# A change to a kernel

A Trainium2 kernel in raw Bass. Each change is traced through the code before it is run; then its result is given, and at the end why.

## The inputs

From the reference program:

~~~python
D_MODEL = 1024
BATCH = 1
SEQ = 256
DEPTH = 1
HEAD_DIM = 64
ROPE_DIM = HEAD_DIM // 4
ROPE_THETA = 500000.0
DIFF_HEADS = 4
DIFF_V_DIM = 2 * HEAD_DIM
NSA_HEADS = 8
NSA_KV_HEADS = 2
NSA_GROUP = NSA_HEADS // NSA_KV_HEADS
N_BRANCH = 3
CMP_BLOCK = 32
CMP_STRIDE = 16
CMP_HIDDEN = 4 * HEAD_DIM
SEL_BLOCK = 64
SEL_TOP_N = 16
WINDOW = 512
D_FF = 2816
Q_BLOCK = 128
SEL_Q_CHUNK = 64
MIX_WIDTH = DIFF_HEADS * DIFF_V_DIM + NSA_HEADS * HEAD_DIM
IN_SIZES = (DIFF_HEADS * 2 * HEAD_DIM, DIFF_HEADS * 2 * HEAD_DIM, DIFF_HEADS * DIFF_V_DIM,
            NSA_HEADS * HEAD_DIM) + (NSA_KV_HEADS * HEAD_DIM,) * 6 + (NSA_HEADS * N_BRANCH,)
IN_WIDTH = sum(IN_SIZES)
EPS = 1e-6
NEG_INF = -1e30
FORCE_SCORE = 1e9
DEPTH_2 = 2
ATTN_HEADS = 16
ATTN_KV_HEADS = 4
ATTN_GROUP = ATTN_HEADS // ATTN_KV_HEADS
ATTN_HEAD_DIM = 64
ATTN_Q_DIM = ATTN_HEADS * ATTN_HEAD_DIM
ATTN_KV_DIM = ATTN_KV_HEADS * ATTN_HEAD_DIM
ATTN_IN_DIM = ATTN_Q_DIM + 2 * ATTN_KV_DIM
WINDOW_2 = 128
def setup_inputs(seed=0):
    out = dict(first_inputs(seed))
    for name, value in second_inputs(seed + 1).items():
        if name != "x":
            out[name + "_2"] = value
    return out
def setup_inputs(seed=0):
    import zlib
    import numpy as np
    out = dict(_drawn_inputs(seed))
    spreads = {}
    factors = {'lambda_k1': 8.0,
     'lambda_q2': 8.0,
     'cmp_pe_k': 8.0,
     'attn_q_gain_2': 7.648,
     'attn_k_gain_2': 8.0,
     'gdn_norm_2': 3.486,
     'ffn_conv_b_2': 5.572,
     'attn_sinks_2': 8.0}
    for name, (base, spread) in spreads.items():
        noise = np.random.default_rng([zlib.crc32(name.encode()), seed]).standard_normal(out[name].shape)
        drawn = base * np.exp(spread * noise) if base else spread * noise
        out[name] = jnp.asarray(drawn.astype(out[name].dtype))
    for name, factor in factors.items():
        out[name] = (out[name] * factor).astype(out[name].dtype)
    return out
~~~

## The kernel

This version passes the check below. Parts that the changes do not touch are left out, as marked.

~~~python
from contextlib import ExitStack
import numpy as _np
import concourse.bass as bass
from concourse import mybir
SEQ, D = 256, 1024
ITEM = 2048
EPS = 1e-6
NEG = -1e30
MIX_Q_ORDER = [0, 4, 1, 5, 2, 6, 3, 7]
ATT_Q_ORDER = [8 * p + 4 * a + j for p in range(2) for j in range(4) for a in range(2)]
ATT_HEADS = [4 * g + h for g in range(4) for h in (0, 2, 1, 3)]
LEVELS = [32, 64]
PARAMS = {"gains": 56, "subln": 1, "gdn_norm": 1, "gdn_conv": 128, "ffn_conv": 144, "ffn_bias": 48, "a_log": 16,
          "dt_bias": 16, "pe": 32, "w2k": 256, "w2v": 128, "lambdas": 256, "qk_gain": 128, "sinks": 16, "small": 448}
CONSTS = {"ident": 128, "causal": 128, "before": 128, "upto": 128, "after": 128, "blocks": 128,
# ... lines 16 to 19 left out
FIRST, N_ITEMS = {}, 0
for _name, _n in COUNTS:
    FIRST[_name] = N_ITEMS
    N_ITEMS += _n
FFNS = {"ff1": (22, False, 0), "ff2": (22, False, 22), "glu1": (24, True, 44), "glu2": (24, True, 68)}
TURNS = ["ff1", "mix_in", "mix_out", "ff2", "att_in", "att_out", "glu1", "gdn_qkv", "gdn_out0", "gdn_out1", "glu2"]
# ... lines 26 to 29 left out
def two_blocks(nc, ins, out):
# ... lines 31 to 33 left out
    with ctx:
        def sb(name, shape, dt=f32):
            return ctx.enter_context(nc.sbuf_tensor(name, shape, dt))
        def sem(name):
            return ctx.enter_context(nc.semaphore(name))
        raw = sb("raw", [128, 3, ITEM])
        w_hi = sb("w_hi", [128, 3, ITEM], f32r)
        w_lo = sb("w_lo", [128, 3, ITEM], f32r)
# ... lines 42 to 56 left out
        def columns(buffer, table, name):
            at = 0
            for n, width in table.items():
# ... lines 60 to 67 left out
        def spread(ap, n, axis=2):
            ap = ap.unsqueeze(axis)
            shape = list(ap.shape)
            shape[axis] = n
            return ap.broadcast_to(tuple(shape))
        ident = C("ident")
        gains = P("gains").rearrange("p (n k) -> p n k", k=8)
        bank = [ctx.enter_context(nc.psum_tensor(f"bank{i}", [128, 512], f32)) for i in range(8)]
        used = [0]
        def room(*shape):
            n = 1
            for s in shape:
# ... lines 80 to 84 left out
            if len(shape) == 1:
                return flat
            names = "abcd"[:len(shape)]
            sizes = {c: s for c, s in zip(names[1:], shape[1:])}
# ... lines 89 to 136 left out
        def small(*shape):
            n = 1
            for s in shape:
# ... lines 140 to 143 left out
            return flat if len(shape) == 1 else flat.rearrange("p (a b) -> p a b", b=shape[1])
# ... lines 145 to 183 left out
        rows_ready, turned, turned_hi, turned_lo = sem("rows_ready"), sem("turned"), sem("turned_hi"), sem("turned_lo")
# ... lines 185 to 196 left out
        expo_turned, expoT_ready, pv_done = sem("expo_turned"), sem("expoT_ready"), sem("pv_done")
# ... lines 198 to 236 left out
        GROUPS = {n: [(0, 4 * g, 4) for g in range(len(h) // 4)] + [(1, 2 * g, 2) for g in range(len(h) // 2)]
                  for n, h in HEADS.items()}
        GROUPS["mix_in"][6:10] = [(1, 0, 2), (1, 4, 2), (1, 2, 2), (1, 6, 2)]
        UNITS = {name: [n for n, (t, h0, _) in enumerate(groups) if name == "att_in" or h0 >= 4]
                 for name, groups in GROUPS.items()}
# ... lines 242 to 263 left out
        def turn(name):
            return 4 * TURNS.index(name)
        block = ctx.enter_context(nc.Block())
        def ffn_order(engine, name, tile, down):
            pairs, i0 = FFNS[name][0] // 2, FIRST[name]
# ... lines 269 to 284 left out
        def _(sp):
# ... lines 286 to 290 left out
            for s in range(3):
                sp.dma_start(raw[:, s, :], ins["weights"][s]).then_inc(slot_loaded[s], 16)
            sp.wait_ge(con_loaded, 16)
            sp.dma_start(con[:, 128:], ins["consts"][:, 128:]).then_inc(con_loaded, 16)
            with sp.Fori(1, N_ITEMS // 3) as r:
                for s in range(3):
                    sp.wait_ge(w_lo_done, 3 * r + s - 2)
                    item = ins["weights"][bass.ds(3 * r + s, 1), :, :]
                    sp.dma_start(raw[:, s, :], item.rearrange("a p n -> p (a n)")).then_inc(slot_loaded[s], 16)
            for i in range(N_ITEMS // 3 * 3, N_ITEMS):
                sp.wait_ge(w_lo_done, i - 2)
                sp.dma_start(raw[:, i % 3, :], ins["weights"][i]).then_inc(slot_loaded[i % 3], 16)
            for t in range(2):
                sp.wait_ge(x_ready, 2 * len(NORMS) + t - 1)
                sp.dma_start(out[128 * t:128 * t + 128, :], x[:, t, :]).then_inc(stored, 16)
            sp.wait_ge(stored, 32)
        @block.tensor
        def _(pe):
            def exact(to, w, left, start, stop, moving_w=False):
                w_parts, l_parts = w, left
                pairs = [(w_parts[0], l_parts[0]), (w_parts[0], l_parts[1]), (w_parts[1], l_parts[0])]
                for n, (a, b) in enumerate(pairs):
                    lhsT, rhs = (b, a) if moving_w else (a, b)
                    last = nc.tensor.matmul(to, lhsT, rhs, start=start and n == 0, stop=stop and n == 2)
                return last
            def weights(i, a, b):
                return w_hi[:, i % 3, a:b], w_lo[:, i % 3, a:b]
            def left(k, a=0, b=SEQ):
                if k >= 8:
                    return hT_hi[:, k - 8, a:b], hT_lo[:, k - 8, a:b]
                return aT_hi[:, k, a:b], aT_lo[:, k, a:b]
            def turn_rows(name, source):
                def turn(t, k):
                    to = turned_bank(name, k // 2)[:, 256 * (k % 2) + 128 * t:256 * (k % 2) + 128 * t + 128]
                    return nc.tensor.transpose(to, source[:, t, 128 * k:128 * k + 128], ident)
                if name in NORMS:
                    for t in range(2):
                        pe.wait_ge(rows_ready, 2 * NORMS.index(name) + t + 1)
                        for k in range(8):
                            last = turn(t, k)
                            if t == 1 and k % 2:
                                last.then_inc(turned, 1)
                    return
                pe.wait_ge(o_normed, 2 if name == "gdn_out0" else 3)
                for k in range(8):
                    if k == 4 and name == "gdn_out1":
                        pe.wait_ge(o_last, 1)
                    turn(0, k)
                    last = turn(1, k)
                    if k % 2:
                        last.then_inc(turned, 1)
            def ffn(name):
                n_tiles, conv, f0 = FFNS[name]
                turn_rows(name, xn)
                def tile(f, i, q):
                    pe.wait_ge(w_lo_done, i + 1 + 6 * q)
                    if f0 + f >= 4:
                        pe.wait_ge(hid_ready, f0 + f - 3 + 4 * q)
                    to = bank[4 + f % 4]
                    for part in range(2):
                        for k in range(8):
                            at = 1024 * part + 128 * k
                            if f == 0 and part == 0 and k % 2 == 0:
                                pe.wait_ge(turned_lo, turn(name) + k // 2 + 1)
                            last = exact(to[:, 256 * part:256 * part + 256], weights(i, at, at + 128), left(k),
                                         k == 0, k == 7)
                    last.then_inc(item_done, 1)
                def down(m, i, q):
                    pe.wait_ge(w_lo_done, i + 1 + 6 * q)
                    pe.wait_ge(hid_lo, f0 + 2 * m + 2 + 4 * q)
                    for y in range(4):
                        t, h = y // 2, y % 2
                        for j in range(2):
                            f = 2 * m + j
                            last = exact(bank[y][:, :], weights(i, 1024 * j + 512 * h, 1024 * j + 512 * h + 512),
                                         left(8 + f % 4, 128 * t, 128 * t + 128), f == 0, f == n_tiles - 1, True)
                        if f == n_tiles - 1 and y == 1:
                            last.then_inc(y_done, 1)
                    last.then_inc(item_done, 1)
                ffn_order(pe, name, tile, down)
            def first_use(i, kk, first):
                for name in ("mix_in", "att_in", "gdn_qkv"):
                    if i == FIRST[name] and first and kk % 2 == 0:
                        pe.wait_ge(turned_lo, turn(name) + kk // 2 + 1)
            def project_small(a, b):
                for kk in range(8):
                    last = exact(bank[7][0:b - a, 0:SEQ], (ws_hi[:, kk, a:b], ws_lo[:, kk, a:b]), left(kk),
                                 kk == 0, kk == 7)
                last.then_inc(small_product, 1)
            def turn_small(n, use):
                pe.wait_ge(small_copied, use + 1)
                for t in range(2):
                    last = nc.tensor.transpose(bank[7][:, 32 * t:32 * t + n], small_T[0:n, 128 * t:128 * t + 128],
# ... lines 384 to 404 stand in the diff
                before = HEAD_BANKS[layer][1]
                pe.wait_ge(heads_ready, before + b + 1)
                if b >= len(to):
                    pe.wait_ge(heads_copied, before + b + 1 - len(to))
                for j in range(2):
                    for t in range(2):
                        at = 128 * (2 * b + j)
                        last = nc.tensor.transpose(bank[to[b % len(to)]][:, 256 * j + 128 * t:256 * j + 128 * t + 128],
                                                   proj[:, t, at:at + 128], ident)
                last.then_inc(heads_turned, 1)
            def project_block(i, n, count_before):
                pe.wait_ge(w_lo_done, i + 1)
                if n >= 3:
                    pe.wait_ge(copied, count_before + n - 2)
                for t in range(2):
                    for kk in range(8):
                        first_use(i, kk, t == 0)
                        last = exact(bank[4 + n % 3][:, 256 * t:256 * t + 256],
                                     weights(i, 256 * kk, 256 * kk + 256), left(kk, 128 * t, 128 * t + 128),
                                     kk == 0, kk == 7, True)
                last.then_inc(item_done, 1)
            def attention(layer):
                groups, base, units, u_base = GROUPS[layer], GROUPS_BEFORE[layer], UNITS[layer], UNITS_BEFORE[layer]
                def scores(n):
                    t, h0, count = groups[n]
                    width = 512 // count
                    to = score_bank[n % 3]
                    if n >= 3:
                        pe.wait_ge(expo_ready, base + n - 2)
                    mask = 0 if t == 0 else (2 if layer == "att_in" else 1)
                    nc.tensor.matmul(to[:, :], ident_b[:, :], masks[:, mask, :], start=True, stop=False)
                    for c in range(count):
                        q, k, half_of, _, _, _ = HEADS[layer][h0 + c]
                        last = nc.tensor.matmul(to[:, width * c:width * c + width],
                                                heads[:, q, 128 * t:128 * t + 128],
                                                padded_key(layer, k, half_of)[:, 0:width],
                                                start=False, stop=c == count - 1)
                    last.then_inc(scores_ready, 1)
                def turn_expo(u):
                    n = units[u]
                    pe.wait_ge(expo_normed, base + n + 1)
                    if u >= 1:
                        pe.wait_ge(expoT_ready, u_base + u)
                    for b in range(4):
                        last = nc.tensor.transpose(bank[6][:, 128 * b:128 * b + 128],
                                                   expo[:, n % 3, 128 * b:128 * b + 128], ident)
                    last.then_inc(expo_turned, 1)
                def values(u):
                    t, h0, count = groups[units[u]]
                    pe.wait_ge(expoT_ready, u_base + u + 1)
                    if layer == "mix_in" and h0 < 8:
                        for c in range(count):
                            _, _, _, v, _, head = HEADS[layer][h0 + c]
                            for kt in range(t + 1):
                                s = 128 * ((t + 1) * c + kt)
                                last = nc.tensor.matmul(bank[t][:, 128 * head:128 * head + 128],
                                                        expoT[:, u % 2, s:s + 128], proj[:, kt, v:v + 128],
                                                        start=kt == 0, stop=kt == t)
                        last.then_inc(pv_done, 1)
                        return
                    pe.wait_ge(v_padded, 1 if layer == "mix_in" else 2)
                    starts = layer == "att_in"
                    ends = starts or (h0 >= 16 and t == 1)
                    for c in range(0, count, 2):
                        _, _, _, v, b, head = HEADS[layer][h0 + c]
                        v = (v - (1280 if layer == "att_in" else 2560)) // 64
                        side = 128 * (v % 2) + (0 if head % 2 else 64)
                        to = bank[b][:, :].rearrange("p (k c) -> p k c", k=2)[:, :, 128 * t:128 * t + 128]
                        both = expoT[:, u % 2, 512 // count * c:512 // count * (c + 2)]
                        both = both.rearrange("p (k a c) -> p k a c", k=2, c=128)
                        for kt in range(t + 1):
                            last = nc.tensor.matmul(to, v_pad[:, kt, v // 2, side:side + 128], both[:, :, kt, :],
                                                    start=starts and head % 2 == 0 and kt == 0,
                                                    stop=ends and head % 2 == 1 and kt == t)
                    last.then_inc(pv_done, 1)
                for n in range(3):
                    scores(n)
                u = 0
                for n in range(len(groups)):
                    if n == units[u]:
# ... lines 485 to 502 left out
            def mixer_projection():
                for p, b in enumerate(MIX_ORDER):
                    i = FIRST["mix_in"] + p
                    if b < 11:
                        project_block(i, projections(p), 0)
                    else:
# ... lines 509 to 511 left out
                        for k in range(8):
                            last = exact(bank[kv][0:30, 0:256], weights(i, 256 * k, 256 * k + 256),
# ... lines 514 to 583 left out
            def attention_projection():
                for p in range(6):
                    project_block(FIRST["att_in"] + p, p, 11)
# ... lines 587 to 592 left out
            def z_part(n):
                for c in range(z_chunks[0], z_chunks[0] + n):
                    i, t, kk = c // 16, c % 16 // 8, c % 8
                    if c % 16 == 0:
                        pe.wait_ge(w_lo_done, FIRST["gdn_z"] + i + 1)
# ... lines 598 to 601 left out
                    last = exact(bank[3 + 4 * (i % 2)][:, 256 * t:256 * t + 256],
                                 weights(FIRST["gdn_z"] + i, 256 * kk, 256 * kk + 256),
                                 left(kk, 128 * t, 128 * t + 128), kk == 0, kk == 7, True)
# ... lines 605 to 607 left out
            def convolved():
# ... lines 609 to 629 left out
                def block_args():
                    pe.wait_ge(g_qk_copied, 8)
                    pe.wait_ge(a_masks, 1)
                    for t in range(2):
                        to = bank[3 + 4 * t]
                        nc.tensor.matmul(to[:, :], ident_b[:, :], masks[:, 0, :], start=True, stop=False)
                        nc.tensor.matmul(to[:, :], C("blocks"), sums_diag.rearrange("p h c -> p (h c)")[:, 512 * t:512 * t + 512],
# ... lines 637 to 649 left out
                for k in range(16):
                    if k == 15:
                        block_args()
                    pe.wait_ge(w_lo_done, FIRST["gdn_qkv"] + k + 1)
                    if k >= 3:
                        pe.wait_ge(g_conv_ready, k - 2)
                    for n in range(2):
                        for kk in range(8):
                            at = 256 * kk + 128 * n
                            first_use(FIRST["gdn_qkv"] + k, kk, n == 0)
                            last = exact(bank[4 + k % 3][:, 256 * n:256 * n + 256],
                                         weights(FIRST["gdn_qkv"] + k, at, at + 128), left(kk), kk == 0, kk == 7)
# ... lines 662 to 806 left out
            turn_rows("gdn_out1", qkv[:, :, 3072:4096])
# ... lines 808 to 810 left out
        def _(act):
# ... lines 812 to 823 left out
            def turn_out(name, scale, banks=range(4)):
                hi = hT_hi if name == "gdn_out1" else aT_hi
# ... lines 826 to 849 left out
            def pre_norm(name):
# ... lines 851 to 857 left out
                split(FIRST[name] + 2)
# ... lines 859 to 888 left out
            def results_done(name, t):
                if t == 0:
                    act.wait_ge(y_done, RESULTS.index(name) + 1)
                else:
                    act.wait_ge(item_done, FIRST[name] + dict(COUNTS)[name])
# ... lines 894 to 920 left out
            def mixer_projection():
                for p, b in enumerate(MIX_ORDER):
                    i = FIRST["mix_in"] + p
# ... lines 924 to 947 left out
            def attention_projection():
                for p in range(6):
                    i = FIRST["att_in"] + p
# ... lines 951 to 1001 left out
            def convolved():
                taps = P("gdn_conv").rearrange("p (f t) -> p f t", t=4)
                for k in range(16):
                    if k == 15:
                        block_decays()
                    act.wait_ge(item_done, FIRST["gdn_qkv"] + k + 1)
# ... lines 1008 to 1014 left out
                    split(FIRST["gdn_qkv"] + k + 3)
# ... lines 1016 to 1060 left out
            def z_gate(i):
                act.wait_ge(item_done, FIRST["gdn_z"] + i + 1)
# ... lines 1063 to 1076 left out
            def delta(b):
# ... lines 1078 to 1091 left out
                for t in range(2):
                    act.wait_ge(r_new, 2 * b + t + 1)
                    nc.scalar.activation(decays[t], bank[2 + 4 * t][:, :], ACT.Copy).then_inc(r_new_copied, 1)
                    if t == 0:
                        act.wait_ge(r_state, b + 1)
                        nc.scalar.activation(inv[0], bank[0][:, :], ACT.Copy).then_inc(r_state_copied, 1)
                        if b in (2, 3):
                            split(FIRST["gdn_z"] + 6 + b)
                        if b == 0:
                            split(FIRST["gdn_z"] + 7)
# ... lines 1102 to 1122 left out
            splits(FIRST["mix_out"], 3)
# ... lines 1124 to 1130 left out
            splits(FIRST["att_out"], 3)
# ... lines 1132 to 1134 left out
            for i in range(4):
                split(FIRST["gdn_z"] + 3 + i)
# ... lines 1137 to 1145 left out
            turn_out("gdn_out1", lambda k: P("gdn_norm"))
            split(FIRST["gdn_z"] + 10)
            splits(FIRST["gdn_out"], 7)
            ffn("glu2")
        @block.gpsimd
        def _(pool):
# ... lines 1152 to 1165 left out
            def power(n, value, result):
                pool.wait_ge(variance_ready, n + 1)
                nc.gpsimd.tensor_tensor(result, value, half[:, 0:1].broadcast_to(result.shape), ALU.pow)\
# ... lines 1169 to 1185 left out
            def norm_heads():
                for p in range(5):
                    pool.wait_ge(head_sums, p + 1)
                    r = head_rstd[:, 8 * p:8 * p + 8]
                    link(nc.gpsimd.tensor_tensor(r, r, half[:, 0:1].broadcast_to(r.shape), ALU.pow))
# ... lines 1191 to 1193 left out
            def root_heads(b):
                pool.wait_ge(o_variance, b + 1)
                r = r16[:, :, 4 * b:4 * b + 4]
                nc.gpsimd.tensor_tensor(r, r, half[:, 0:1].unsqueeze(2).broadcast_to(r.shape), ALU.pow)\
# ... lines 1198 to 1231 left out
            for j in range(8):
                pool.wait_ge(g_variance, j + 1)
                r = qk_rstd[:, 4 * j:4 * j + 4]
                link(nc.gpsimd.tensor_tensor(r, r, half[:, 0:1].broadcast_to(r.shape), ALU.pow))
# ... lines 1236 to 1241 left out
            nc.gpsimd.tensor_copy(masks[:, 1, :].rearrange("p (h c) -> p h c", h=4), spread(C("after"), 4, 1))
# ... lines 1243 to 1257 left out
            for i in range(FIRST["gdn_z"] + 3, FIRST["gdn_z"] + 7):
# ... lines 1259 to 1262 left out
            def assemble(b, t, to, blocks):
                h = 16 * t + 4 * b
                return nc.gpsimd.tensor_tensor(to.rearrange("p (h q c) -> p h q c", h=4, q=4),
                                               spread(blocks[:, h:h + 4, :], 4, 2),
                                               spread(C("blocks").rearrange("p (q c) -> p q c", q=4), 4, 1), ALU.mult)
# ... lines 1268 to 1290 left out
        def _(dve):
# ... lines 1292 to 1307 left out
            def turn_out(name, scale, banks=range(4)):
                n = TURNS.index(name)
                hi, lo = (hT_hi, hT_lo) if name == "gdn_out1" else (aT_hi, aT_lo)
                for j in banks:
# ... lines 1312 to 1320 left out
                    last.then_inc(turned_lo, 1)
            def pre_norm(name):
# ... lines 1323 to 1334 left out
                split(FIRST[name] + 2)
# ... lines 1336 to 1361 left out
            def plain_sum(name):
                for t in range(2):
                    if t == 0:
                        dve.wait_ge(y_done, RESULTS.index(name) + 1)
                    else:
                        dve.wait_ge(item_done, FIRST[name] + dict(COUNTS)[name])
# ... lines 1368 to 1402 left out
            def rope(b, cos, sin):
# ... lines 1404 to 1406 left out
                parts = [rot[:, a, at:at + 64].rearrange("p (t h d) -> p t h d", t=2, d=8) for a in range(4)]
                cos, sin = spread(cos, 4, 2), spread(sin, 4, 2)
                for to, a, c in zip(parts, (x1, x2, x2, x1), (cos, sin, cos, sin)):
                    last = nc.vector.tensor_tensor(to, a, c, ALU.mult)
                link(last)
                nc.vector.tensor_tensor(x1, parts[0], parts[1], ALU.subtract)
                nc.vector.tensor_tensor(x2, parts[2], parts[3], ALU.add).then_inc(heads_ready, 1)
            def mixer_projection():
                table = C("rope").rearrange("p (f t c) -> p f t c", f=2, t=2)
                for p, b in enumerate(MIX_ORDER):
# ... lines 1417 to 1420 left out
                    split(FIRST["mix_in"] + p + 3)
# ... lines 1422 to 1447 left out
                    if p in (6, 8):
                        kv = (p - 6) // 2
                        dve.wait_ge(item_done, FIRST["mix_in"] + p + 1)
# ... lines 1451 to 1468 left out
            def attention_projection():
                for p in range(6):
# ... lines 1471 to 1482 left out
                    split(FIRST["att_in"] + p + 3)
# ... lines 1484 to 1586 left out
            def convolved():
                taps = P("gdn_conv").rearrange("p (f t) -> p f t", t=4)
                for k in range(16):
# ... lines 1590 to 1600 left out
                    split(FIRST["gdn_qkv"] + k + 3)
# ... lines 1602 to 1681 left out
            def delta(b):
# ... lines 1683 to 1734 left out
                if b == 0:
                    split(FIRST["gdn_z"] + 7)
                if b in (2, 3):
                    split(FIRST["gdn_z"] + 6 + b)
# ... lines 1739 to 1751 left out
                        nc.vector.tensor_copy(rows[:, :, 0, :], spread(C("before"), 2, 1))
# ... lines 1753 to 1760 left out
                for t in range(2):
                    last = nc.vector.tensor_scalar(ang[:, t, 0:8], C("inv_freq"), pos[:, t:t + 1], None, ALU.mult)
                link(last)
                link(nc.vector.tensor_scalar(trig[:, 3, :].rearrange("p (t c) -> p t c", t=2), ang[:, :, 0:8],
                                             0.15915494309189535, 12582912.0, ALU.mult, ALU.add))
                link(nc.vector.tensor_scalar(trig[:, 3, :], trig[:, 3, :], 12582912.0, None, ALU.subtract))
                rest = trig[:, 0, :]
                link(nc.vector.tensor_copy(rest.rearrange("p (t c) -> p t c", t=2), ang[:, :, 0:8]))
                for part in (6.28125, 0.0019350051879882812, 3.019916e-07):
                    link(nc.vector.scalar_tensor_tensor(rest, trig[:, 3, :], -part, rest, ALU.mult, ALU.add))
                nc.vector.tensor_scalar(rest, rest, 3.1415925, -3.1415925, ALU.min, ALU.max).then_inc(trig_args, 1)
                dve.wait_ge(lam_expo, 1)
                link(nc.vector.tensor_tensor(lam[:, 4:5], lam[:, 2:3], lam[:, 3:4], ALU.subtract))
                nc.vector.tensor_scalar(lam[:, 5:6], lam[:, 4:5], -1.0, -0.2, ALU.mult, ALU.add)
                dve.wait_ge(trig_done, 1)
                nc.vector.tensor_copy(cos_sin[:, 2:4, :].rearrange("p a b -> p (a b)"), trig[:, 1, :])
                link(nc.vector.tensor_tensor(trig[:, 3, :], trig[:, 2, :], trig[:, 2, :], ALU.mult))
                nc.vector.tensor_scalar(cos_sin[:, 0:2, :].rearrange("p a b -> p (a b)"), trig[:, 3, :], -2.0, 1.0,
                                        ALU.mult, ALU.add)
                link(nc.vector.tensor_scalar(neg_sinks, P("sinks"), -1.0, None, ALU.mult))
            dve.wait_ge(con_loaded, 16)
            dve.wait_ge(par_loaded, 32)
            ffn("ff1")
            post_norm("ff1", 0, 0.5)
            pre_norm("mix_in")
            mixer_projection()
            attention("mix_in")
            turn_out("mix_out", nsa_scale, range(2, 4))
            for i in range(FIRST["mix_out"], FIRST["mix_out"] + 3):
                split(i + 3)
            post_norm("mix_out", 1, 1.0)
            ffn("ff2")
            post_norm("ff2", 2, 0.5)
            pre_norm("att_in")
            attention_projection()
            attention("att_in")
            turn_out("att_out", lambda k: 1.0)
            for i in range(FIRST["att_out"], FIRST["att_out"] + 3):
                split(i + 3)
            plain_sum("att_out")
            ffn("glu1")
            plain_sum("glu1")
            pre_norm("gdn_qkv")
            convolved()
            solve_blocks()
            for b in range(4):
                delta(b)
            z_gate(7)
            out_variances(3)
            dve.wait_ge(o_rstd, 4)
            v = qkv[:, :, 3584:4096].rearrange("p t (h d) -> p t h d", h=4)
            link(nc.vector.tensor_tensor(v, v, spread(r16[:, :, 12:16], 128, 3), ALU.mult))
            for half_of in range(2):
                o = qkv[:, :, 3584 + 256 * half_of:3840 + 256 * half_of]
                last = nc.vector.tensor_tensor(o, o, z_silu[:, 6 + half_of, :].rearrange("p (t c) -> p t c", t=2), ALU.mult)
            last.then_inc(o_last, 1)
            turn_out("gdn_out0", lambda k: P("gdn_norm"))
            turn_out("gdn_out1", lambda k: P("gdn_norm"))
            split(FIRST["gdn_z"] + 10)
            for i in range(FIRST["gdn_out"], FIRST["gdn_out"] + 7):
                split(i + 3)
            plain_sum("gdn_out")
            ffn("glu2")
            plain_sum("glu2")
def _pack_columns(w, blocks):
    k = w.shape[0] // 128
    return w.reshape(k, 128, w.shape[1] // blocks, blocks).transpose(2, 1, 0, 3)
def _ffn_items(w_gate, w_up, w_down):
    gate = _pack_columns(w_gate, 128)
    up = _pack_columns(w_up, 128)
    n = gate.shape[0]
    tiles = [_np.stack([gate[f], up[f]], 1).reshape(128, ITEM) for f in range(n)]
    down = w_down.reshape(n // 2, 2, 128, D).transpose(0, 2, 1, 3).reshape(n // 2, 128, ITEM)
    order = [tiles[0], tiles[1]]
    for m in range(1, n // 2):
        order += [tiles[2 * m], tiles[2 * m + 1], down[m - 1]]
    return order + [down[n // 2 - 1]]
def _column_items(w):
    out = []
    for block in _pack_columns(w, 256):
# ... lines 1841 to 1846 stand in the diff
    return v.reshape(n, 128).T
def _stream(a):
    w = a["w_in"][0]
    cut = _np.split(w, _np.cumsum([512, 512, 512, 512] + [128] * 6), axis=1)
    dq, dk, dv, nq, kc, vc, ks, vs, kw, vw, gl = cut
    mix = _np.concatenate([dq, dk, _heads(nq, MIX_Q_ORDER), ks, kw, dv, kc, vc, vs, vw], 1)
    att = a["attn_w_in_2"][0]
    att = _np.concatenate([_heads(att[:, :1024], ATT_Q_ORDER), att[:, 1024:]], 1)
    gdn = a["gdn_w_in_2"][0]
    up0, up1 = a["ffn_w_up_2"]
# ... lines 1857 to 1867 stand in the diff
def _parameters(a, small):
    def rows(v):
        return _np.broadcast_to(v.reshape(1, -1), (128, v.size))
    def taps(w):
        return w.reshape(w.shape[0], -1, 128).transpose(2, 1, 0).reshape(128, -1)
    def pe(v):
        return v.reshape(16, 128).T
    gains = [a["ff1_norm_pre"][0], a["mix_norm_pre"][0], a["ff2_norm_pre"][0], a["mixer_norm_2"][0],
             a["ffn_norm_2"][0], a["mixer_norm_2"][1], a["ffn_norm_2"][1]]
    w2k = a["cmp_k_w2"][0].reshape(2, 128, 1, 64).transpose(1, 0, 2, 3)
    p = {
        "gains": _np.concatenate([_column(g, 8) for g in gains], 1),
        "subln": a["diff_subln"][0].reshape(128, 1),
        "gdn_norm": a["gdn_norm_2"][0].reshape(128, 1),
        "gdn_conv": taps(a["gdn_conv_2"][0]),
        "ffn_conv": _np.concatenate([taps(a["ffn_conv_2"][0]), taps(a["ffn_conv_2"][1])], 1),
        "ffn_bias": _np.concatenate([_column(a["ffn_conv_b_2"][0], 24), _column(a["ffn_conv_b_2"][1], 24)], 1),
        "a_log": rows(a["gdn_a_log_2"]),
        "dt_bias": rows(a["gdn_dt_bias_2"]),
        "pe": _np.concatenate([pe(a["cmp_pe_k"][0]), pe(a["cmp_pe_v"][0])], 1),
        "w2k": _np.broadcast_to(w2k, (128, 2, 2, 64)).reshape(128, 256),
        "w2v": a["cmp_v_w2"][0].reshape(2, 128, 64).transpose(1, 0, 2).reshape(128, 128),
        "lambdas": rows(_np.concatenate([a["lambda_q1"], a["lambda_k1"], a["lambda_q2"], a["lambda_k2"]], 1)),
        "qk_gain": rows(_np.concatenate([a["attn_q_gain_2"], a["attn_k_gain_2"]], 1)),
        "sinks": rows(a["attn_sinks_2"][0, ATT_HEADS]),
        "small": small,
    }
    assert list(p) == list(PARAMS) and all(p[n].shape == (128, PARAMS[n]) for n in p)
    return _np.concatenate(list(p.values()), 1)
def _constants():
    i, j = _np.arange(128)[:, None], _np.arange(128)[None, :]
    f = lambda m: m.astype(_np.float32)
    t = _np.arange(256).reshape(2, 128).T[:, :, None]
    valid = (_np.arange(16) < 15) & (_np.arange(16) * 16 + 31 <= t)
    inv = 500000.0 ** (-_np.arange(0, 16, 2, dtype=_np.float32) / 16)
    inv = inv.astype(_np.float32)
    angle = t.astype(_np.float32) * inv
    c = {
        "ident": f(i == j),
        "causal": NEG * f(j > i),
        "before": NEG * f(j <= i),
        "upto": f(i <= j),
        "after": NEG * f(j < i),
        "blocks": f(i // 32 == j // 32),
        "neg_eye": -f(i % 32 == j[:, 0:32]),
        "not_below": -NEG * f(j[:, 0:32] <= i % 32),
        "cmp_valid": f(valid).reshape(128, 32),
        "own_head": f(i // 16 == _np.array([2 * (h % 4) + h // 4 for h in range(8)])[None, :]),
        "spread": f((i == j % 16) & (i < 15)),
        "rope": _np.stack([_np.cos(angle), _np.sin(angle)], 1).reshape(128, 32),
        "inv_freq": _np.broadcast_to(inv, (128, 8)),
        "ones": _np.ones((128, 128)),
    }
    assert list(c) == list(CONSTS) and all(c[n].shape == (128, CONSTS[n]) for n in c)
    return _np.concatenate([v.astype(_np.float32) for v in c.values()], 1)
def kernel(**inputs):
    import concourse.bacc as _bacc
    from concourse.bass_utils import run_bass_kernel_spmd as _run
    a = {k: _np.asarray(v) for k, v in inputs.items()}
    stream, small = _stream(a)
    arrays = {
        "weights": stream,
        "params": _parameters(a, small),
        "consts": _constants(),
        "x": a["x"].reshape(SEQ, D),
        "post_gains": _np.concatenate([a["ff1_norm_post"], a["mix_norm_post"], a["ff2_norm_post"]], 0),
        "positions": a["positions_2"].reshape(2, 128).T,
    }
    arrays = {k: _np.ascontiguousarray(v) for k, v in arrays.items()}
    nc = _bacc.Bacc("TRN2", target_bir_lowering=False, num_devices=1)
    ins = {k: nc.dram_tensor(k, v.shape, mybir.dt.from_np(v.dtype), kind="ExternalInput").ap()
           for k, v in arrays.items()}
    out = nc.dram_tensor("out", (SEQ, D), mybir.dt.float32, kind="ExternalOutput").ap()
    two_blocks(nc, ins, out)
    r = _run(nc, [arrays], core_ids=[0])
    return r.results[0]["out"].reshape(1, SEQ, D)
~~~

## The check

Each version is built for the chip and then run in the instruction-level simulator with its race detector on. The run must end, and the outputs must be finite and agree with the reference within bounds. A version can fail by a data race, a semaphore race, a deadlock, NaN or inf, wrong values, a read of memory that it has not written, or a refusal by the build. The simulator fills memory that was never written with NaN and refuses most reads of bytes that still belong to an earlier tile.

## Change 1, to the kernel above

~~~diff
--- before.py
+++ after.py
@@ -384,21 +384,23 @@
                                                ident[0:n, 0:n])
                 last.then_inc(gates_ready, 1)
             def project_out(name, halves=1):
-                for c in range(4):
-                    for h in range(halves):
-                        i = FIRST[name] + halves * c + h
+                parts = 2 * halves
+                for h in range(2):
+                    for q in range(parts):
+                        i = FIRST[name] + parts * h + q
                         pe.wait_ge(w_lo_done, i + 1)
                         for t in range(2):
-                            for kk in range(8):
-                                if c == 0 and halves == 1 and t == 0 and kk % 2 == 0:
+                            for n in range(4):
+                                kk = 4 * q + n
+                                if h == 0 and halves == 1 and t == 0 and kk % 2 == 0:
                                     pe.wait_ge(turned_lo, turn(name) + kk // 2 + 1)
-                                if c == 0 and halves == 2 and kk == 0 and 2 * h + t < 3:
-                                    pe.wait_ge(turned_lo, turn("gdn_out1") + (1, 3, 4)[2 * h + t])
-                                last = exact(bank[2 * t + c // 2][:, 256 * (c % 2):256 * (c % 2) + 256],
-                                             weights(i, 256 * kk, 256 * kk + 256),
-                                             left(8 * h + kk, 128 * t, 128 * t + 128),
-                                             h == 0 and kk == 0, h == halves - 1 and kk == 7, True)
-                            if t == 0 and c == 3 and h == halves - 1:
+                                if h == 0 and halves == 1 and t == 1 and kk == 0:
+                                    pe.wait_ge(turned_lo, turn(name) + 3)
+                                if h == 0 and halves == 2 and n == 0 and (q == 0 or q == 2 and t == 0):
+                                    pe.wait_ge(turned_lo, turn("gdn_out1") + (1, 3, 4)[q + t])
+                                last = exact(bank[2 * t + h][:, :], weights(i, 512 * n, 512 * n + 512),
+                                             left(kk, 128 * t, 128 * t + 128), kk == 0, kk == 8 * halves - 1, True)
+                            if t == 0 and h == 1 and q == parts - 1:
                                 last.then_inc(y_done, 1)
                         last.then_inc(item_done, 1)
             def turn_heads(layer, b, to):
@@ -1841,6 +1843,10 @@
         for h in range(block.shape[1] // 8):
             out.append(block[:, 8 * h:8 * h + 8].reshape(128, ITEM))
     return out
+def _wide_items(w):
+    k = w.shape[0] // 128
+    blocks = w.reshape(k // 4, 4, 128, w.shape[1] // 512, 512).transpose(3, 0, 2, 1, 4)
+    return list(blocks.reshape(-1, 128, ITEM))
 def _heads(cols, order, size=64):
     return _np.concatenate([cols[:, size * h:size * h + size] for h in order], 1)
 def _column(v, n):
@@ -1857,11 +1863,11 @@
     items = _ffn_items(a["ff1_w_gate"][0], a["ff1_w_up"][0], a["ff1_w_down"][0])
     blocks = _column_items(mix) + _column_items(a["cmp_k_w1"][0]) + _column_items(a["cmp_v_w1"][0])
     items += [blocks[b] for b in MIX_ORDER]
-    items += _column_items(a["w_out"][0])
+    items += _wide_items(a["w_out"][0])
     items += _ffn_items(a["ff2_w_gate"][0], a["ff2_w_up"][0], a["ff2_w_down"][0])
-    items += _column_items(att) + _column_items(a["attn_w_out_2"][0])
+    items += _column_items(att) + _wide_items(a["attn_w_out_2"][0])
     items += _ffn_items(up0[:, :3072], up0[:, 3072:], a["ffn_w_down_2"][0])
-    items += _column_items(gdn[:, :6144]) + _column_items(a["gdn_w_out_2"][0])
+    items += _column_items(gdn[:, :6144]) + _wide_items(a["gdn_w_out_2"][0])
     items += _ffn_items(up1[:, :3072], up1[:, 3072:], a["ffn_w_down_2"][1])
     small = _np.concatenate([gl, gdn[:, 6144:]], 1).reshape(8, 128, 56).transpose(1, 0, 2)
     return _np.stack(items), small.reshape(128, 448)
~~~

### Trace

Step 1. The hunks.
Hunk 1, `project_out`: the loops change from column quarter c, then half h, to column half h, then K part q. Item index, PSUM slice (`bank[2 * t + h][:, :]`), moving operand (512 columns), start/stop flags, the `turned_lo` waits and the `y_done` condition all change. `w_lo_done` and `item_done` stay.
Hunk 2: a new host function `_wide_items`.
Hunk 3: w_out, attn_w_out_2 and gdn_w_out_2 use it in `_stream`.

Step 2. Does the host packing match what the engine indexes? For w of 1024 x 1024, k = 8. `w.reshape(k // 4, 4, 128, w.shape[1] // 512, 512)` gives (2, 4, 128, 2, 512) with row = 128 * (4 * q + n) + p and column = 512 * h + c. `transpose(3, 0, 2, 1, 4)` gives (h, q, p, n, c) = (2, 2, 128, 4, 512). `reshape(-1, 128, ITEM)` makes item 2 * h + q, partition p, offset 512 * n + c. The kernel takes `i = FIRST[name] + parts * h + q` with parts = 2, and `weights(i, 512 * n, 512 * n + 512)`. They agree. For gdn_w_out_2, 2048 rows give k = 16, so four q values and items 4 * h + q; parts = 4. They agree again.

Step 3. Do item counts move? Old: 4 column blocks x 1 half = 4 items, and 4 x 2 = 8. New: 2 x 2 = 4 and 2 x 4 = 8. `FIRST` and `N_ITEMS` therefore still fit, and each entry is (128, 2048), which `_np.stack` accepts beside the other items.

Step 4. Is the matmul legal? `moving_w` is True, so lhsT is `left(kk, 128 * t, 128 * t + 128)`, 128 x 128, and rhs is 512 wide. The output is 512 fp32, or 2048 bytes: exactly one bank, which the Trainium skill's PSUM page gives as the limit of one matmul. `down` already uses this shape. kk runs to 7, or to 15 for halves = 2. `left` sends 8 and up to `hT_hi[:, k - 8]`, the same index the old `8 * h + kk` produced.

Step 5. Accumulation flags. Within halves = 1, h = 0: q = 0, t = 0 writes bank 0 with kk 0..3, start at kk 0. Then t = 1 writes bank 2, start at its own kk 0. q = 1 continues bank 0 with kk 4..7, stop at 7, then bank 2. Two groups are now open at once. Does one start clear the other's bits? The PSUM page limits the clear to the bank holding the output, and banks 0 and 2 differ. `exact` puts start only on its first product (`start and n == 0`) and stop only on the third. h = 1 uses banks 1 and 3 in the same way. For halves = 2, the last q = 3, n = 3 gives kk = 15 = 8 * 2 - 1, the stop. Every group has one start and one stop.

Step 6. Does the output layout match the readers? Old: c // 2 chose the bank and c % 2 its half, so bank 2 * t + h held columns 512 * h onward. New: the same bank holds the same columns. `down` in the FFN uses y = 2 * t + h too.

Step 7. Data waits for halves = 1. At h = 0, t = 0: q = 0 waits at kk 0 and 2 for turn + 1 and + 2; q = 1 waits at kk 4 and 6 for + 3 and + 4. t = 1 follows on the same queue and reads the same kk over other columns of aT. Each `turned_lo` step covers both row tiles, since the old code also waited only at t == 0. No operand is read before its wait.

Step 8. Bank reuse for halves = 1. Formerly bank 2 was first written after all four waits, because t = 0 ran through kk = 7. Now bank 2 is written in item 0, when only + 2 has been waited on. Could that overwrite a bank still being drained? The transposed outputs fill banks before `turn_out`: `values` writes `bank[b]` as (k c) with k = 2, the layout of `turned_bank(name, k // 2)`. The new line `if h == 0 and halves == 1 and t == 1 and kk == 0` waits for `turn(name) + 3` before bank 2's first matmul, so the third drain has ended. Banks 1 and 3 are first written at h = 1, after + 4. Bank 0 follows + 1 as before. The body of `turned_bank` and the b values are left out; that drain 2 reads bank 2 is supported by the gdn case, where the passing code waited for + 3 at exactly t = 1's first write to bank 2.

Step 9. Waits for halves = 2. Old: (h, t) = (0,0), (0,1), (1,0) waited + 1, + 3, + 4 of gdn_out1. New: n == 0 with q = 0 gives indices 0 and 1, so + 1 before bank 0 and + 3 before bank 2; q = 2, t = 0 gives index 2, so + 4 before kk = 8, the first hT read. q = 1 reads kk 4..7 of aT, filled by gdn_out0, which the counter passed earlier. `turn(name)` is not evaluated for "gdn_out", since `halves == 1` stands ahead of it in both conditions.

Step 10. Can a wait close a cycle? For att_out, item 0 needs + 3 and item 1 needs + 4. The vector engine runs `turn_out("att_out", ...)` before `split(i + 3)`, so it needs no new item first. For gdn_out, items 0 and 1 are splits gdn_z + 8 and + 9, from `split(FIRST["gdn_z"] + 6 + b)` with b = 2, 3. Item 2 is `split(FIRST["gdn_z"] + 10)`, after both turn_outs. Its wait for + 4 is then already on its way. The queue never waits for something behind its own unissued transposes: `turn_rows("gdn_out1", ...)` is printed ahead of the end of the tensor program, though the calls of `project_out` are unseen.

Step 11. `y_done`: it fires at t = 0, h = 1, q = parts - 1, on bank 1's final product. Bank 0 closed during h = 0. The Trainium skill states that matmuls complete in program order, so both t = 0 banks are complete. `item_done` is attached to t = 1's last matmul of each item, a different instruction; the final item closes bank 3, and bank 2 closed in h = 0. Readers of t = 1 wait for `FIRST[name] + dict(COUNTS)[name]`, still the last item.

Step 12. Weighing. Packing, indices, flags, and signals agree. The riskiest new access is the early write of bank 2 in item 0, closed by `pe.wait_ge(turned_lo, turn(name) + 3)`. What remains is the unseen bank mapping for mix_out and att_out. The version is expected to pass.

Verdict before the run: it passes the check (chance of passing: 91 in 100).

### Result

The version passed the check. It also gave the right result on a Trainium2 chip.

## Why change 1 passed

A near version failed with a data race:

~~~text
PsumBankConflict: PSUM bank conflict (core 0): PE WRITE(bank2) and the earlier Activation READ(bank2) both use PSUM bank 2, partitions 0-31, and nothing orders them: the earlier instruction is Activation instruction #220 and engine PE is only synchronized with Activation instructions through #219.
Prior Instruction I-7125 : ACT Activation wait:S[pv_done]>=13 out=[dt.float32r@aT_hi_set+1024:[[2048, 128], [1, 512]]] in=[dt.float32@bank2_set:[[512, 128], [1, 512]], 0, dt.float32@con_set+1040:[[1168, 128], [1, 1]], 0] func=ActivationFunctionType.Copy  update:S[turned_hi]++1
[cut]
~~~

From that version to this one:

~~~diff
--- before.py
+++ after.py
@@ -395,4 +395,6 @@
                                 if h == 0 and halves == 1 and t == 0 and kk % 2 == 0:
                                     pe.wait_ge(turned_lo, turn(name) + kk // 2 + 1)
+                                if h == 0 and halves == 1 and t == 1 and kk == 0:
+                                    pe.wait_ge(turned_lo, turn(name) + 3)
                                 if h == 0 and halves == 2 and n == 0 and (q == 0 or q == 2 and t == 0):
                                     pe.wait_ge(turned_lo, turn("gdn_out1") + (1, 3, 4)[q + t])
~~~

The riskiest spot is `bank[2 * t + h]` with `halves == 1`. The old order ran t = 0 through kk 0 to 7 and so waited for all four `turned_lo` steps before t = 1 wrote bank 2. The new order reaches t = 1 inside item 0, after kk 0..3, when only `turn(name) + 2` has been awaited. `turn_rows` pairs k into `turned_bank(name, k // 2)`, whose body is left out; that the third step drains bank 2 here is read from the message above.

The near version lacks the `t == 1 and kk == 0` wait. Its message names PE WRITE(bank2) against Activation READ(bank2), #220, with PE synchronized only through #219: one Activation instruction short, though the message does not say what #219 is. The read fills `aT_hi_set+1024` with 512 values, which as a count of elements is kk 4 and 5, the third pair. The added `turn(name) + 3` wait orders that read before the write. Banks 1 and 3 wait for h = 1, after + 4; bank 0 follows + 1.

The rule is a skill page's: two engines must not access one PSUM bank and quadrant at once, reads included. It and the message agree. The near version on a chip: not run. Host packing, flags and `y_done` hold as printed.

The trace in hindsight. Step 8 decided it: it found that bank 2 is written when "only + 2 has been waited on" and closed this with `turn(name) + 3`, the very line the near version lacks. Steps 8 and 12 rested on the left-out body of `turned_bank`; the near message settles that doubt for bank 2 in the turn it shows, since its Activation read of bank2 fills kk 4 and 5, the third pair, and lies beyond the synchronized point. Step 10 rested on the unseen calls of `project_out` and the left-out item counts; the pass shows that the run ends. Step 7 took from the old waits that a step covers both row tiles; the 512-wide read in the message agrees.

To carry over. When a matmul loop over PSUM banks is reordered so that a bank is first written earlier, recount which drain waits the tensor queue has passed by that first write, separately from the waits that protect its SBUF operands.
